# A change to a kernel

A Trainium2 kernel in raw Bass. Each change is traced through the code before it is run; then its result is given, and at the end why.

## The inputs

From the reference program:

~~~python
D_MODEL = 1024
BATCH = 1
SEQ = 512
DEPTH = 1
N_META = 16
D_CONV_GRP = D_MODEL
CONV_WIDTH = 3
CONV_HEADS = 8
SSD_HEADS = 16
SSD_HEAD_DIM = 64
D_SSD = SSD_HEADS * SSD_HEAD_DIM
SSD_GROUPS = 4
D_STATE = 128
SSD_CONV = 4
CHUNK = 128
D_MIX = D_CONV_GRP + D_SSD
SSD_XBC = D_SSD + 2 * SSD_GROUPS * D_STATE
D_IN_PROJ = 3 * D_CONV_GRP + D_SSD + SSD_XBC + SSD_HEADS
N_EXPERTS = 32
TOP_K = 4
D_FF = D_MODEL
SWIGLU_ALPHA = 1.702
SWIGLU_LIMIT = 7.0
MOE_BLOCK = 128
EPS = 1e-5
kernel_name = "hymba_conv_ssd_moe_layer"
_drawn_inputs = setup_inputs
def setup_inputs(seed: int = 0) -> dict:
    key = jax.random.key(seed)
    ks = jax.random.split(key, 24)
    f32 = jnp.float32
    nrm = lambda k, shp, s: jax.random.normal(k, shp, f32) * s
    dt = jnp.exp(jax.random.uniform(ks[9], (DEPTH, SSD_HEADS), f32)
                 * (jnp.log(0.1) - jnp.log(0.001)) + jnp.log(0.001))
    return {
        "x": nrm(ks[0], (BATCH, SEQ, D_MODEL), 1.0),
        "meta_tokens": nrm(ks[1], (N_META, D_MODEL), 1.0),
        "norm_mix_w": 1.0 + nrm(ks[2], (DEPTH, D_MODEL), 0.02),
        "w_in": nrm(ks[3], (DEPTH, D_MODEL, D_IN_PROJ), D_MODEL ** -0.5),
        "conv_short_w": nrm(ks[4], (DEPTH, CONV_WIDTH, D_CONV_GRP), CONV_WIDTH ** -0.5),
        "conv_norm_w": 1.0 + nrm(ks[5], (DEPTH, D_CONV_GRP), 0.02),
        "ssd_conv_w": nrm(ks[6], (DEPTH, SSD_CONV, SSD_XBC), SSD_CONV ** -0.5),
        "ssd_conv_b": nrm(ks[7], (DEPTH, SSD_XBC), 0.01),
        "ssd_dt_bias": dt + jnp.log(-jnp.expm1(-dt)),
        "ssd_a_log": jnp.log(jax.random.uniform(ks[8], (DEPTH, SSD_HEADS), f32, 1.0, 16.0)),
        "ssd_d": 1.0 + nrm(ks[10], (DEPTH, SSD_HEADS), 0.1),
        "ssd_norm_w": 1.0 + nrm(ks[11], (DEPTH, D_SSD), 0.02),
        "w_out": nrm(ks[12], (DEPTH, D_MIX, D_MODEL), D_MIX ** -0.5),
        "norm_ffn_w": 1.0 + nrm(ks[13], (DEPTH, D_MODEL), 0.02),
        "router_w": nrm(ks[14], (DEPTH, D_MODEL, N_EXPERTS), D_MODEL ** -0.5),
        "router_b": nrm(ks[15], (DEPTH, N_EXPERTS), 0.01),
        "w_gate_up": nrm(ks[16], (DEPTH, N_EXPERTS, D_MODEL, 2 * D_FF), D_MODEL ** -0.5),
        "b_gate_up": nrm(ks[17], (DEPTH, N_EXPERTS, 2 * D_FF), 0.01),
        "w_down": nrm(ks[18], (DEPTH, N_EXPERTS, D_FF, D_MODEL), D_FF ** -0.5),
        "b_down": nrm(ks[19], (DEPTH, N_EXPERTS, D_MODEL), 0.01),
        "norm_final_w": 1.0 + nrm(ks[20], (D_MODEL,), 0.02),
    }
def setup_inputs(seed=0):
    import zlib
    import numpy as np
    out = dict(_drawn_inputs(seed))
    spreads = {}
    factors = {'b_gate_up': 8.0, 'b_down': 8.0, 'norm_final_w': 2.946}
    for name, (base, spread) in spreads.items():
        noise = np.random.default_rng([zlib.crc32(name.encode()), seed]).standard_normal(out[name].shape)
        drawn = base * np.exp(spread * noise) if base else spread * noise
        out[name] = __import__('jax').numpy.asarray(drawn.astype(out[name].dtype))
    for name, factor in factors.items():
        out[name] = (out[name] * factor).astype(out[name].dtype)
    return out
~~~

## The kernel

This version passes the check below. Parts that the changes do not touch are left out, as marked.

~~~python
from contextlib import ExitStack
import numpy as np
import concourse.bass as bass
from concourse import mybir
F32 = mybir.dt.float32
F32R = mybir.dt.float32r
BF16 = mybir.dt.bfloat16
I32 = mybir.dt.int32
U32 = mybir.dt.uint32
ALU = mybir.AluOpType
ACT = mybir.ActivationFunctionType
AX_X = mybir.AxisListType.X
ds = bass.ds
P = 128
D = 1024
KC = D // P
META = 16
SEQ = 512
LEN = META + SEQ
TT = SEQ // P
HEADS, HD = 16, 64
GROUPS = 4
PER_GROUP = HEADS // GROUPS
XBC_TILES = 16
EXPERTS, TOPK = 32, 4
EPS = 1e-5
ALPHA, LIMIT = 1.702, 7.0
BLOCK = 96
BLOCKS_MAX = -(-SEQ // BLOCK)
CAPACITY = BLOCKS_MAX * BLOCK
LIST = 2 * EXPERTS
PAD = 4096
# ... lines 33 to 44 stand in the diff
PAR = {}
_n = 0
# ... lines 47 to 51 left out
class Steps:
    def __init__(self, eng, sem):
        self.eng, self.sem, self.before, self.n = eng, sem, 0, 0
    def done(self, ins):
        ins.then_inc(self.sem, 1)
        self.n += 1
    def settled(self):
        self.eng.wait_ge(self.sem, self.before + self.n)
    def enter(self, i, per):
        self.start, self.per = self.before + self.n, per
        self.before, self.n = i * per + self.start, 0
    def leave(self, times):
        assert self.n == self.per, (self.n, self.per)
        self.before, self.n = self.start + self.per * times, 0
def build(nc, xT_d, xrow_d, par_d, wdt_d, win_d, wout_d, rows_d, rw_d, rb_d, moe_d, bgu_d, bd_d, out_d):
    ctx = ExitStack()
    with ctx:
        def sem(name):
            return ctx.enter_context(nc.semaphore(name))
        def sb(name, shape, dt=F32):
            return ctx.enter_context(nc.sbuf_tensor(name, shape, dt))
        acs_d = nc.dram_tensor("acs_scratch", [TT, HEADS, P], F32).ap()
        n2_d = nc.dram_tensor("n2_scratch", [SEQ, D], F32).ap()
        table_d = nc.dram_tensor("slot_table", [EXPERTS * CAPACITY, 2], I32).ap()
# ... lines 76 to 91 stand in the diff
        with nc.sbuf_tensor("reg_tq", [P, 2 * 532 + 2 * LEN], F32) as reg_tq:
            pass
# ... lines 94 to 100 stand in the diff
            if len(shape) == 2:
                v = v.rearrange("p (a b) -> p a b", a=shape[0])
            if len(shape) == 3:
                v = v.rearrange("p (a b c) -> p a b c", a=shape[0], b=shape[1])
            return v
# ... lines 106 to 122 left out
        z_sb = view(reg_v, 0, 2, SEQ)
        sq_odd = view(reg_t, 0, 2, 532)
        score = view(ring, 4 * PIECE, HEADS, P)
# ... lines 126 to 157 stand in the diff
        wdt = sb("wdt", [P, KC * HEADS])
        dtk = sb("dtk", [P, (TT + 1) * 80])
        dec = sb("dec", [P, HEADS])
        ident = sb("ident", [P, P])
# ... lines 162 to 185 left out
        blocks = sb("blocks", [P, 2 * LIST + 6], I32)
        idx_next = sb("idx_next", [P, 2], I32)
# ... lines 188 to 197 stand in the diff
        nh_ready, nl_ready = sem("nh_ready"), sem("nl_ready")
        wh_ready, wl_ready = sem("wh_ready"), sem("wl_ready")
        rs_raw, rs_root = sem("rs_raw"), sem("rs_root")
        tile_done, free_a, free_b = sem("tile_done"), sem("free_a"), sem("free_b")
# ... lines 202 to 212 left out
        yz_ready, group_done, ys_ready = sem("yz_ready"), sem("group_done"), sem("ys_ready")
# ... lines 214 to 217 left out
        n2T_done, n2T_ready, logit_done, top_ready, gate_e, m_ready = (
# ... lines 219 to 233 stand in the diff
        yk_in, o_sum, o_ms, o_ready, out_out = (
# ... lines 235 to 240 left out
        B_TILES, B_USES = 6, 8
        TD_B = XBC_TILES
        TD_C = TD_B + B_USES * TT
        WT_B = XBC_TILES
        WT_C = WT_B + B_TILES * TT
        FREE_C = 1 + XBC_TILES // 2 + 4 * TT
        FREE0 = 1 + XBC_TILES // 2
# ... lines 248 to 260 stand in the diff
            return par[:, ds(PAR[name] + at, n)]
        block = ctx.enter_context(nc.Block())
        @block.sync
        def _(sp):
# ... lines 265 to 268 left out
            sp.dma_start(slot(0)[:, 0:KC * 256], win_d[0]).then_inc(w_in[0], 16)
            sp.dma_start(wdt[:, :], wdt_d).then_inc(par_in, 16)
            sp.dma_start(slot(1)[:, 0:KC * 256], win_d[1]).then_inc(w_in[1], 16)
            sp.dma_start(rw[:, :], rw_d).then_inc(router_in, 16)
            sp.dma_start(rb[:, :], rb_d).then_inc(router_in, 16)
            def hold(sem, value):
                sp.wait_ge(sem, value)
                sp.sem_inc(sp_passed, 1)
            with sp.Fori(1, A_ITER) as i:
                for s in range(2):
                    hold(wl_ready, i * A_TILES - 1 + s)
                    sp.dma_start(slot(s)[:, 0:KC * 256], win_d[ds(2 * i + s, 1)]).then_inc(w_in[s], 16)
# ... lines 281 to 295 left out
            sp.dma_start(acs_d.rearrange("c h l -> h c l"),
                         t2[0:HEADS, META:LEN].rearrange("h (c l) -> h c l", c=TT)).then_inc(acs_out, 16)
# ... lines 298 to 300 left out
            for s in range(4):
                if s < 3:
                    sp.wait_ge(wl_ready, WT_B + B_TILES * (TT - 1) + 4 + s)
                sp.dma_start(slot(s)[:, 0:KC * 256], win_d[8 + 3 * TT + s]).then_inc(w_in[s], 16)
            sp.wait_ge(y_done, TT)
            def wout(r, s):
                sp.dma_start(slot(s)[:, 0:2 * D], wout_d[r]).then_inc(w_in[s], 16)
# ... lines 308 to 312 left out
            sp.wait_ge(y_free, TT)
# ... lines 314 to 326 stand in the diff
                if m + 2 < TT:
                    sp.dma_start(x_res[:, m % 2, :], xrow_d[(m + 2) * P:(m + 3) * P, :]).then_inc(x_res_in[m % 2], 16)
                if m == 2:
                    for n in range(8):
# ... lines 331 to 333 left out
                        else:
                            q = n % SLOTS
                            sp.dma_start(slot(q), moe_d[0, q]).then_inc(w_in[q], 16)
            sp.wait_ge(list_ready, 1)
            sp.dma_start(list_d, more_i[0:EXPERTS, 0:2]).then_inc(list_out, 16)
# ... lines 339 to 364 stand in the diff
                    sp.wait_ge(o_sum, m - 2)
                rows = yk_d[0:DUMP].rearrange("(k t) d -> t k d", k=TOPK)[m * P:(m + 1) * P]
                if 0 < m < TT - 1:
                    sp.dma_start(yk[:, m % 3 * TOPK:(m % 3 + 1) * TOPK, :], rows).then_inc(yk_in[m % 3], 16)
                else:
                    for hf in range(2):
                        sp.dma_start(yk[:, 2 * hf:2 * hf + 2, :], rows[:, 2 * hf:2 * hf + 2, :]
                                     ).then_inc(yk_in[0] if hf == 0 else yk_half[m // (TT - 1)], 16)
# ... lines 373 to 377 left out
        def _(pool):
# ... lines 379 to 409 left out
            def hold(*waits):
                for sem, value in waits:
                    pool.wait_ge(sem, value)
                pool.sem_inc(pool_passed, 1)
# ... lines 414 to 430 left out
            pool.wait_ge(table_out, 16 * TT * TOPK)
            for s in n2_out:
                pool.wait_ge(s, 16 * TT // 2)
            def gather():
                g.indirect_dma_start(out=xg[0:BLOCK, :], out_offset=None, in_=n2_d,
                                     in_offset=bass.IndirectOffsetOnAxis(ap=idx_next[0:BLOCK, 0:1].bitcast(U32), axis=0),
                                     bounds_check=SEQ - 1, oob_is_err=False).then_inc(x_in, 16)
            def scatter():
                g.indirect_dma_start(out=yk_d, in_=y_sb[0:BLOCK, :], in_offset=None,
                                     out_offset=bass.IndirectOffsetOnAxis(ap=idx_prev[0:BLOCK, 1:2].bitcast(U32), axis=0),
                                     bounds_check=DUMP + BLOCK - 1, oob_is_err=False).then_inc(y_out, 16)
            pool.dma_start(idx_next[0:BLOCK, :], table_d[0:BLOCK, :]).then_inc(idx_in, 16)
            pool.wait_ge(idx_in, 16)
# ... lines 444 to 476 stand in the diff
            hold((y_out, n_blocks * 16 + 16))
        @block.scalar
        def _(act):
# ... lines 480 to 489 left out
            for c in range(KC):
                act.wait_ge(norm_ready, c + 1)
                a.copy(n_hi[:, c, :], nT[:, c, :]).then_inc(nh_ready, 1)
            def split(n, done, s, t, here=None):
                if here is not None:
                    act.wait_ge(w_in[s], here)
                if done is not None:
                    act.wait_ge(tile_done, done)
                a.copy(w_hi[:, n % 2, :], slot(s)[:, t * KC * P:(t + 1) * KC * P]).then_inc(wh_ready, 1)
# ... lines 499 to 507 left out
            for c in range(TT + 1):
                lo, hi = (0, META) if c == 0 else (META + (c - 1) * P, META + c * P)
# ... lines 510 to 567 left out
            for k in range(KC):
# ... lines 569 to 583 left out
                if g >= 2:
                    act.wait_ge(ys_ready, 2 * g - 2)
# ... lines 586 to 589 left out
            def root(m):
                act.wait_ge(h2_ready, m + 1)
                a.activation(junk, h2[:, m, :], ACT.Square, accum_out=small[:, m:m + 1]).then_inc(h2_ss, 1)
                act.wait_ge(rs_raw, GROUPS + 1 + m)
                a.activation(small[:, m:m + 1], small[:, m:m + 1], ACT.Sqrt).then_inc(rs_root, 1)
            def route(m):
                act.wait_ge(n2T_done, m + 1)
                act.wait_ge(logit_done, m)
                a.copy(n2T.rearrange("p c t -> p (c t)"),
                       bank[:, 2 * m:2 * m + 2, :].rearrange("p a b -> p (a b)")).then_inc(n2T_ready, 1)
# ... lines 600 to 611 stand in the diff
            route(1)
# ... lines 613 to 658 stand in the diff
                act.wait_ge(o_sum, m + 1)
                a.activation(junk, o_sb[m], ACT.Square, accum_out=small[:, m:m + 1]).then_inc(h2_ss, 1)
# ... lines 661 to 663 left out
        def _(dve):
# ... lines 665 to 667 left out
            def rooted(base=None):
                roots[0] += 1
                dve.wait_ge(rs_root, roots[0] if base is None else base)
# ... lines 671 to 673 left out
            for hf in range(2):
                v.tensor_scalar(t1[:, hf * HALF:(hf + 1) * HALF], pair(hf, 0, HALF), 1.0 / D, EPS, ALU.mult, ALU.add
                                ).then_inc(free[hf], 1)
# ... lines 677 to 708 left out
            for c in range(TT + 1):
                lo, hi = (0, META) if c == 0 else (META + (c - 1) * P, META + c * P)
# ... lines 711 to 737 left out
            v.tensor_tensor(xw[0:META, :, :], bank[0:META, 4:6, :].rearrange("p a (h d) -> p (a h) d", d=HD),
                            dtk[0:META, 32:48].unsqueeze(2).to_broadcast([META, HEADS, HD]), ALU.mult).then_inc(meta_x, 1)
            dve.wait_ge(meta_done, 1)
            v.tensor_copy(state.rearrange("p h d -> p (h d)"),
# ... lines 742 to 749 stand in the diff
                    return i * 4 + FREE0 + n
# ... lines 751 to 756 left out
                def head_norms(i, gated=None):
# ... lines 758 to 763 left out
                    for t in range(2):
                        yc = y_turns[:, ds(i * 2 + t, 1), :].rearrange("p o l -> p (o l)")
                        v.scalar_tensor_tensor(yc, yc, par[:, ds(i * 2 + (t + PAR["conv_norm"] - 2), 1)],
                                               sqb[:, t, 0:SEQ], ALU.mult, ALU.mult).then_inc(yc_ready, 1)
# ... lines 768 to 879 left out
            def choose(m):
# ... lines 881 to 898 left out
                v.tensor_copy(m_bf[:, m * EXPERTS:(m + 1) * EXPERTS], logit).then_inc(m_ready, 1)
# ... lines 900 to 902 left out
                gm = gates[:, m * TOPK:(m + 1) * TOPK]
                steps.done(v.tensor_scalar(gm, gm, small[:, 6:7], None, ALU.mult))
            def place(m):
# ... lines 906 to 908 left out
                steps.done(v.tensor_tensor(picked, onehot[:, m * TOPK:(m + 1) * TOPK, :],
                                           posb[:, m, :].unsqueeze(1).to_broadcast([P, TOPK, EXPERTS]), ALU.mult))
                steps.settled()
                pm = pos_f[:, m * TOPK:(m + 1) * TOPK]
# ... lines 913 to 922 stand in the diff
            place(0)
# ... lines 924 to 951 left out
            for k in range(TOPK):
                for m in range(TT):
# ... lines 954 to 956 left out
                    else:
                        ins = v.scalar_tensor_tensor(gm[:, m, :], onehot[:, c, :], gates[:, c:c + 1], gm[:, m, :],
                                                     ALU.mult, ALU.add)
# ... lines 960 to 1008 stand in the diff
                b = 2 * (m % 2)
                v.tensor_tensor(h2[:, m, :], h2[:, m, :], bank[:, b:b + 2, :].rearrange("p a b -> p (a b)"), ALU.add
# ... lines 1011 to 1038 left out
        def _(pe):
            mm = nc.tensor.matmul
# ... lines 1041 to 1071 left out
            for c in range(TT + 1):
                lo, hi = (0, META) if c == 0 else (META + (c - 1) * P, META + c * P)
# ... lines 1074 to 1089 left out
            with pe.Fori(0, TT) as i:
# ... lines 1091 to 1128 left out
                for t in range(2):
                    pe.wait_ge(sq_ready, i * 2 + (KC + 1 + t))
                    pe.wait_ge(free[t], i * 4 + FREE0 + 3)
                    mm(pair(t, 0, SEQ), ones[:, :], sqb[:, t, 0:SEQ], start=True, stop=True).then_inc(tile_done, 1)
# ... lines 1133 to 1139 left out
            for k in range(KC):
# ... lines 1141 to 1143 left out
                pe.wait_ge(free[k % 2], FREE_C + k // 2)
                for c in range(KC):
# ... lines 1146 to 1154 stand in the diff
            pe.wait_ge(state_ready, TT + 1)
# ... lines 1156 to 1164 left out
            def wout_here(r):
                pe.wait_ge(w_in[WOUT_SLOT[r]], 16 * WOUT_USE[r])
# ... lines 1167 to 1229 left out
            pe.sem_inc(out_done, 1)
# ... lines 1231 to 1233 left out
            def x_transposes(n):
                pe.wait_ge(x_in, n * 16)
                for c in range(KC):
                    ins = nc.tensor.transpose(bank[:, 6 + c // 4, (c % 4) * BLOCK:(c % 4 + 1) * BLOCK],
                                              xg[0:BLOCK, c * P:(c + 1) * P], ident[0:BLOCK, 0:BLOCK])
                ins.then_inc(xtr_done, 1)
            pe.wait_ge(gm_ready, 1)
            for m in range(TT):
                ins = nc.tensor.transpose(bank[0:EXPERTS, 5, m * P:(m + 1) * P], gm[:, m, :], ident[:, :])
            ins.then_inc(gmT_done, 1)
# ... lines 1244 to 1305 stand in the diff
            for m in range(TT):
# ... lines 1307 to 1312 left out
def kernel(**inputs):
# ... lines 1314 to 1334 left out
    w_in = a["w_in"][0]
# ... lines 1336 to 1340 left out
    win = np.stack([tiled(np.concatenate([w_in[:, m:m + P], w_in[:, n:n + P]], axis=1)) for m, n in pairs])
# ... lines 1342 to 1357 stand in the diff
    args = [nc.dram_tensor(k, x.shape, mybir.dt.from_np(x.dtype), kind="ExternalInput").ap() for k, x in arrays.items()]
    out = nc.dram_tensor("out_0", (SEQ, D), F32, kind="ExternalOutput").ap()
# ... lines 1360 to 1362 left out
~~~

## The check

Each version is built for the chip and then run in the instruction-level simulator with its race detector on. The run must end, and the outputs must be finite and agree with the reference within bounds. A version can fail by a data race, a semaphore race, a deadlock, NaN or inf, wrong values, a read of memory that it has not written, or a refusal by the build. The simulator fills memory that was never written with NaN and refuses most reads of bytes that still belong to an earlier tile.

## Change 1, to the kernel above

~~~diff
--- before.py
+++ after.py
@@ -33,12 +33,13 @@
 GU, DN = 8, 4
 PIECE = KC * 256
 PIECES = GU + DN
-BUFFERS = 3
-POOL_PIECES = (5, 10)
-N_POOL = len(POOL_PIECES)
-N_DVE = PIECES - N_POOL
+LANES, LANE = 4, 32
+OWN = 384
+BANK_FF = OWN // 2
+SHARED = 128
+Y_OWN, Y_SHARED = 768, 256
+DUMP = TOPK * SEQ
 FF_HALF = 512
-DUMP = TOPK * SEQ
 SLOTS = 6
 HALF = LEN // 2
 CHALF = (SEQ + 4) // 2
@@ -76,16 +77,19 @@
         list_d = nc.dram_tensor("block_list", [EXPERTS, 2], I32).ap()
         yk_d = nc.dram_tensor("expert_rows", [DUMP + BLOCK, D], F32).ap()
         ring = sb("ring", [P, SLOTS * PIECE])
-        reg_a = sb("reg_a", [P, XBC_TILES * LEN])
+        with nc.sbuf_tensor("reg_a", [P, XBC_TILES * LEN], F32) as reg_a:
+            pass
+        late_a = sb("late_a", [P, 7360])
+        bias_t = sb("bias_t", [P, XBC_TILES * LEN - 7360], F32R)
         with nc.sbuf_tensor("reg_vcs", [P, (2 + 2 * KC) * SEQ], F32) as reg_vcs:
             pass
-        moe_r = sb("moe_r", [P, 3200], F32R)
-        moe_f = sb("moe_f", [P, (2 + 2 * KC) * SEQ - 3200])
+        moe_f = sb("moe_f", [P, 9088])
+        sel = sb("sel", [P, P], F32R)
         reg_v, reg_cs = reg_vcs[:, 0:2 * SEQ], reg_vcs[:, 2 * SEQ:]
-        n_hi = sb("n_hi", [P, KC, LEN], F32R)
-        n_lo = sb("n_lo", [P, KC, LEN], F32R)
-        w_hi = sb("w_hi", [P, 2, KC * P], F32R)
-        w_lo = sb("w_lo", [P, 2, KC * P], F32R)
+        with (nc.sbuf_tensor("n_hi", [P, KC, LEN], F32R) as n_hi, nc.sbuf_tensor("n_lo", [P, KC, LEN], F32R) as n_lo,
+              nc.sbuf_tensor("w_hi", [P, 2, KC * P], F32R) as w_hi, nc.sbuf_tensor("w_lo", [P, 2, KC * P], F32R) as w_lo):
+            pass
+        ring2 = sb("ring2", [P, 2 * KC * LEN + 4 * KC * P])
         reg_k = sb("reg_k", [P, XBC_TILES * P])
         reg_x = sb("reg_x", [P, 2 * D])
         reg_b = sb("reg_b", [P, 2 * D])
@@ -94,7 +98,7 @@
         bias_r = sb("bias_r", [P, 2 * 532 + 2 * LEN], F32R)
         reg_t, reg_q = reg_tq[:, 0:2 * 532], reg_tq[:, 2 * 532:]
         def slot(s):
-            return ring[:, s * PIECE:(s + 1) * PIECE]
+            return ring[:, s * PIECE:(s + 1) * PIECE] if s < SLOTS else ring2[:, (s - SLOTS) * PIECE:(s - SLOTS + 1) * PIECE]
         def view(region, at, *shape):
             n = int(np.prod(shape))
             v = region[:, at:at + n]
@@ -126,32 +130,30 @@
         acs_b = view(ring, 5 * PIECE, HEADS, P)
         pk, t1, t2, t3 = (view(reg_cs, LEN * (KC + n), LEN) for n in range(4))
         pad_tile = view(reg_cs, LEN * (KC + 4), EXPERTS * CAPACITY * 2 // P).bitcast(I32)
-        h2 = view(reg_a, 0, TT, D)
+        h2 = view(late_a, 0, TT, D)
         w_ffn, w_fin = view(reg_k, 0, D), view(reg_k, D, D)
         x_res = view(reg_x, 0, 2, D)
         n2b = view(reg_b, 0, 2, D)
         n2T = view(reg_v, 0, KC, P)
-        junk = view(reg_a, 7360, D)
-        onehot = view(reg_a, 4096, TT * TOPK, EXPERTS)
-        posb = view(reg_a, 4608, TT, EXPERTS)
-        picked = view(reg_a, 4736, TOPK, EXPERTS)
-        logit = view(reg_a, 4864, EXPERTS)
-        flag = view(reg_a, 4928, EXPERTS, BLOCKS_MAX - 1)
-        cum = view(reg_a, 5120, EXPERTS * (BLOCKS_MAX - 1))
-        hit = view(reg_a, 5312, EXPERTS * (BLOCKS_MAX - 1))
-        hit2 = view(reg_a, 5504, EXPERTS * (BLOCKS_MAX - 1))
-        gm = view(reg_a, 5696, TT, EXPERTS)
-        b_down = view(reg_a, 5824, D)
-        gT = view(reg_a, 6848, TT, P)
-        xg = view(moe_f, 0, D)
+        junk = view(late_a, 5824, D)
+        onehot = view(late_a, 4096, TT * TOPK, EXPERTS)
+        posb = view(late_a, 4608, TT, EXPERTS)
+        picked = view(late_a, 4736, TOPK, EXPERTS)
+        logit = view(late_a, 4864, EXPERTS)
+        flag = view(late_a, 4928, EXPERTS, BLOCKS_MAX - 1)
+        cum = view(late_a, 5120, EXPERTS * (BLOCKS_MAX - 1))
+        hit = view(late_a, 5312, EXPERTS * (BLOCKS_MAX - 1))
+        hit2 = view(late_a, 5504, EXPERTS * (BLOCKS_MAX - 1))
+        gm = view(late_a, 5696, TT, EXPERTS)
+        b_down = view(reg_x, 0, D)
+        gT = view(late_a, 6848, TT, P)
+        xg = view(moe_f, 5120, D)
         y_sb = view(moe_f, 1024, D)
-        glu, sig, lin, actv = (view(moe_f, 2048 + n * FF_HALF, FF_HALF) for n in range(4))
-        x_hi, x_lo, act_hi, act_lo = (view(moe_r, n * KC * BLOCK, KC, BLOCK) for n in range(4))
-        sel = view(moe_r, 4 * KC * BLOCK, BLOCK)
-        bias_raw = reg_tq[0:64, 0:2 * D]
-        bias_hl = bias_r[0:64, 0:2 * D]
-        parts = [[t[:, :, :].rearrange("p c l -> p (c l)") for t in pair_] for pair_ in ((n_hi, w_hi), (n_lo, w_lo))]
-        wp_hi, wp_lo = ([part[0][:, 0:2 * D], part[0][:, 2 * D:4 * D], part[1][:, 0:2 * D]] for part in parts)
+        xT = view(moe_f, 2048, KC, BLOCK)
+        actT = [view(moe_f, 2816 + n * OWN, 3, P) for n in range(2)]
+        glu, sig, lin, actv = (view(moe_f, 3584 + n * OWN, 2, BANK_FF) for n in range(4))
+        N_BIAS = 4 * 2 * BANK_FF
+        bias_raw = reg_tq[:, 0:N_BIAS]
         yk = view(ring, 0, 3 * TOPK, D)
         o_sb = [view(r, n * D, D) for r in (reg_b, reg_x) for n in range(2)]
         par = sb("par", [P, PAR_W])
@@ -188,10 +190,11 @@
         idx_now = sb("idx_now", [P, 2], I32)
         idx_prev = sb("idx_prev", [P, 2], I32)
         sel_of = sb("sel_of", [P, EXPERTS])
+        sel_lane = sb("sel_lane", [P, P])
         bank = ctx.enter_context(nc.psum_tensor("bank", [P, 8, 512], F32))
         xT_in = [sem(f"xT_in{n}") for n in range(4)]
         par_in, rows_in, router_in = sem("par_in"), sem("rows_in"), sem("router_in")
-        w_in = [sem(f"w_in{s}") for s in range(SLOTS)]
+        w_in = [sem(f"w_in{s}") for s in range(PIECES)]
         consts = sem("consts")
         table_filled, acs_out, acs_in = sem("table_filled"), sem("acs_out"), sem("acs_in")
         sq_ready, sq_used, norm_ready = sem("sq_ready"), sem("sq_used"), sem("norm_ready")
@@ -219,15 +222,13 @@
             sem("n2T_done"), sem("n2T_ready"), sem("logit_done"), sem("top_ready"), sem("gate_e"), sem("m_ready"))
         rank_done, pos_ready, table_out, list_ready, list_out, list_in = (
             sem("rank_done"), sem("pos_ready"), sem("table_out"), sem("list_ready"), sem("list_out"), sem("list_in"))
-        idx_in, idx_moved, x_in, xtr_done, xh_ready, xT_ready = (
-            sem("idx_in"), sem("idx_moved"), sem("x_in"), sem("xtr_done"), sem("xh_ready"), sem("xT_ready"))
-        sel_base, sel_ready, bias_in, bias_temp, bias_ready = (
-            sem("sel_base"), sem("sel_ready"), sem("bias_in"), sem("bias_temp"), sem("bias_ready"))
-        hi_ready, lo_dve, lo_pool, hi_used, piece_used = (
-            sem("hi_ready"), sem("lo_dve"), sem("lo_pool"), sem("hi_used"), sem("piece_used"))
-        gu_free, glu_ready, sig_ready, act_ready = (
-            sem("gu_free"), sem("glu_ready"), sem("sig_ready"), sem("act_ready"))
-        atr_done, ah_ready, al_ready = sem("atr_done"), sem("ah_ready"), sem("al_ready")
+        idx_in, idx_moved, x_in, xtr_done, xT_ready = (
+            sem("idx_in"), sem("idx_moved"), sem("x_in"), sem("xtr_done"), sem("xT_ready"))
+        sel_ready, bias_in, bias_high, bias_ready = (
+            sem("sel_ready"), sem("bias_in"), sem("bias_high"), sem("bias_ready"))
+        piece_used, gu_free, glu_ready, sig_ready, act_ready = (
+            sem("piece_used"), sem("gu_free"), sem("glu_ready"), sem("sig_ready"), sem("act_ready"))
+        atr_done, actT_ready = sem("atr_done"), sem("actT_ready")
         y_ready, y_out, y_room = sem("y_ready"), sem("y_out"), sem("y_room")
         bd_in, gm_ready, gmT_done, gmT_ready, bias_done, bias_added = (
             sem("bd_in"), sem("gm_ready"), sem("gmT_done"), sem("gmT_ready"), sem("bias_done"), sem("bias_added"))
@@ -248,13 +249,9 @@
         WOUT_SLOT = [4, 5, 0, 1, 2, 3, 4, 5]
         WOUT_USE = [1, 1, 10, 10, 6, 2, 2, 2]
         LAST_TILE = [2, 3, 4, 5, 6, 7, 0, 1]
-        HELD = [11, 11, 6, 2, 2, 2]
+        HELD = [11, 11, 6, 2, 2, 2] + [0] * (PIECES - SLOTS)
         Z_AT = [(0, 0), (1, 0), (0, 1), (1, 1), (2, 0), (2, 1), (3, 0), (3, 1)]
         Z_USE = [9, 9, 5, 1]
-        def dve_count(q):
-            return sum(n not in POOL_PIECES for n in range(q + 1))
-        def pool_count(q):
-            return sum(n in POOL_PIECES for n in range(q + 1))
         def pair(k, hf, n):
             return bank[:, 2 * (k % 2) + hf, 0:n]
         def col(name, at, n=1):
@@ -314,13 +311,14 @@
             sp.dma_start(reg_k[:, :], rows_d).then_inc(rows_in, 16)
             for m in range(2):
                 sp.dma_start(x_res[:, m, :], xrow_d[m * P:(m + 1) * P, :]).then_inc(x_res_in[m], 16)
-            sp.dma_start(b_down[0:EXPERTS, :], bd_d).then_inc(bd_in, 16)
-            sp.wait_ge(ys_ready, 2 * GROUPS)
-            for n in range(2):
-                sp.dma_start(bias_raw[n * EXPERTS:(n + 1) * EXPERTS, :], bgu_d).then_inc(bias_in, 16)
             for r in (6, 7):
                 sp.wait_ge(wout_used, r - 5)
                 wout(r, WOUT_SLOT[r])
+            sp.wait_ge(ys_ready, 2 * GROUPS)
+            sp.dma_start(bias_raw, bgu_d).then_inc(bias_in, 16)
+            sp.wait_ge(tile_done, TD_C + KC)
+            for q in range(SLOTS, PIECES):
+                sp.dma_start(slot(q), moe_d[0, q]).then_inc(w_in[q], 16)
             for m in range(TT):
                 sp.wait_ge(n2_ready, m + 1)
                 sp.dma_start(n2_d[m * P:(m + 1) * P, :], n2b[:, m % 2, :]).then_inc(n2_out[m % 2], 16)
@@ -339,26 +337,20 @@
             sp.wait_ge(list_out, 16)
             sp.dma_start(blocks[0:1, 2 * EXPERTS:2 * LIST],
                          list_d.rearrange("(o q) t -> o (q t)", o=1)).then_inc(list_in, 16)
-            def pieces(j, e, first):
-                for q in range(first, PIECES):
-                    back, before = (j, q - SLOTS) if q >= SLOTS else (j - 1, q + PIECES - SLOTS)
-                    if before in POOL_PIECES:
-                        hold(lo_pool, back * N_POOL + pool_count(before))
-                    else:
-                        hold(lo_dve, back * N_DVE + dve_count(before))
-                    sp.dma_start(slot(q % SLOTS), moe_d[ds(e, 1), q].rearrange("o p w -> (o p) w")
-                                 ).then_inc(w_in[q % SLOTS], 16)
-            pieces(0, 0, SLOTS)
+            def pieces(j, e):
+                for q in range(PIECES):
+                    hold(piece_used, j * PIECES + (q + 2 - PIECES))
+                    sp.dma_start(slot(q), moe_d[ds(e, 1), q].rearrange("o p w -> (o p) w")).then_inc(w_in[q], 16)
             with sp.Fori(1, EXPERTS) as j:
-                pieces(j, j, 0)
+                pieces(j, j)
             sp.wait_ge(list_in, 16)
             n_blocks = sp.value_load(blocks[0:1, 2 * LIST + 4:2 * LIST + 5], min_val=EXPERTS, max_val=LIST - 1)
             with sp.If(n_blocks > EXPERTS):
                 with sp.Fori(EXPERTS, n_blocks) as j:
                     e = sp.value_load(blocks[0:1, ds(2 * j + 1, 1)], min_val=0, max_val=EXPERTS - 1)
-                    pieces(j, e, 0)
-            hold(lo_dve, n_blocks * N_DVE)
-            hold(lo_pool, n_blocks * N_POOL)
+                    pieces(j, e)
+            hold(piece_used, n_blocks * PIECES + 1)
+            sp.dma_start(b_down[0:EXPERTS, :], bd_d).then_inc(bd_in, 16)
             hold(y_out, n_blocks * 16 + 16)
             for m in range(TT):
                 if m >= 3:
@@ -444,33 +436,22 @@
             gather()
             pool.wait_ge(list_in, 16)
             n_blocks = pool.value_load(blocks[0:1, 2 * LIST + 4:2 * LIST + 5], min_val=EXPERTS, max_val=LIST - 1)
-            pool.wait_ge(sel_base, 1)
-            g.tensor_copy(sel[0:64, :], sel_of[0:64, 0:1].to_broadcast([64, BLOCK])).then_inc(sel_ready, 1)
             pool.wait_ge(x_in, 16)
             steps.done(g.tensor_copy(idx_now[0:BLOCK, :], idx_next[0:BLOCK, :]))
             steps.settled()
             pool.sem_inc(y_room, 1)
             with pool.Fori(0, n_blocks) as j:
-                def low(q):
-                    hold((hi_ready, j * PIECES + q + 1), (piece_used, j * PIECES + q + 1))
-                    g.tensor_tensor(wp_lo[q % BUFFERS], slot(q % SLOTS), wp_hi[q % BUFFERS].bitcast(F32), ALU.subtract
-                                    ).then_inc(lo_pool, 1)
                 base = pool.value_load(blocks[0:1, ds(2 * j + 2, 1)], min_val=0, max_val=EXPERTS * CAPACITY - BLOCK)
                 pool.dma_start(idx_next[0:BLOCK, :], table_d[ds(base, BLOCK), :]).then_inc(idx_in, 16)
                 hold((idx_in, j * 16 + 32), (xtr_done, j + 1))
                 gather()
                 hold((y_ready, j + 1))
                 scatter()
-                hold((hi_used, j * PIECES + BUFFERS + 1))
-                e = pool.value_load(blocks[0:1, ds(2 * j + 3, 1)], min_val=0, max_val=EXPERTS - 1)
-                g.tensor_copy(sel[0:64, :], sel_of[0:64, ds(e, 1)].to_broadcast([64, BLOCK])).then_inc(sel_ready, 1)
                 hold((y_out, j * 16 + 16), (x_in, j * 16 + 32))
                 pool.sem_inc(y_room, 1)
                 g.tensor_copy(idx_prev[0:BLOCK, :], idx_now[0:BLOCK, :]).then_inc(idx_moved, 1)
                 hold((idx_moved, j * 2 + 1))
                 g.tensor_copy(idx_now[0:BLOCK, :], idx_next[0:BLOCK, :]).then_inc(idx_moved, 1)
-                for q in POOL_PIECES:
-                    low(q)
                 hold((idx_moved, j * 2 + 2))
             hold((y_ready, n_blocks + 1))
             scatter()
@@ -600,12 +581,21 @@
                 act.wait_ge(top_ready, m + 1)
                 a.activation(gates[:, m * TOPK:(m + 1) * TOPK], top[:, 0:TOPK], ACT.Exp, bias=small[:, 4:5],
                              accum_out=small[:, 5:6]).then_inc(gate_e, 1)
-            act.wait_ge(bias_in, 32)
-            act.wait_ge(piece_used, BUFFERS)
-            a.copy(wp_hi[0][0:64, :], bias_raw).then_inc(bias_temp, 1)
-            act.wait_ge(bias_temp, 1)
-            a.copy(bias_hl[0:EXPERTS, :], wp_hi[0][0:EXPERTS, :].bitcast(F32)).then_inc(bias_ready, 1)
+            act.wait_ge(bias_in, 16)
+            for n in range(LANES):
+                rows = slice(n * EXPERTS, (n + 1) * EXPERTS)
+                if n % 2 == 0:
+                    a.copy(bias_r[rows, 0:N_BIAS], bias_raw[rows, :]).then_inc(bias_ready, 1)
+            def bias_rest(half):
+                cols = slice(half * (N_BIAS // 2), (half + 1) * (N_BIAS // 2))
+                if half:
+                    act.wait_ge(bias_ready, 4)
+                for n in (1, 3):
+                    rows = slice(n * EXPERTS, (n + 1) * EXPERTS)
+                    a.copy(bias_t[rows, 0:N_BIAS // 2], bias_raw[rows, cols]).then_inc(bias_high, 1)
+            bias_rest(0)
             root(0)
+            bias_rest(1)
             root(1)
             route(0)
             root(2)
@@ -613,46 +603,24 @@
             route(2)
             root(3)
             route(3)
-            def x_transposed(n):
-                act.wait_ge(xtr_done, n)
-                a.copy(x_hi.rearrange("p (a c) t -> p a (c t)", a=2), bank[:, 6:8, 0:4 * BLOCK]).then_inc(xh_ready, 1)
-            def y_evict(count):
-                act.wait_ge(piece_used, count * PIECES - PIECES + BUFFERS)
-                act.wait_ge(y_room, count)
-                a.copy(y_sb[0:BLOCK, :], bank[0:BLOCK, 4:6, :].rearrange("p a b -> p (a b)")).then_inc(y_ready, 1)
             act.wait_ge(gmT_done, 1)
             a.copy(gT[0:EXPERTS].rearrange("p m t -> p (m t)"), bank[0:EXPERTS, 5, :]).then_inc(gmT_ready, 1)
-            x_transposed(1)
+            def y_evict(count):
+                act.wait_ge(piece_used, count * PIECES - PIECES)
+                act.wait_ge(y_room, count)
+                y = bank[:, 4:6, :].rearrange("p a b -> p (a b)")
+                for t in range(3):
+                    a.copy(y_sb[t * LANE:(t + 1) * LANE, Y_OWN:], y[3 * LANE:, t * Y_SHARED:(t + 1) * Y_SHARED])
+                a.copy(y_sb[0:BLOCK, 0:Y_OWN], y[0:BLOCK, 0:Y_OWN]).then_inc(y_ready, 1)
             act.wait_ge(list_in, 16)
             n_blocks = act.value_load(blocks[0:1, 2 * LIST + 4:2 * LIST + 5], min_val=EXPERTS, max_val=LIST - 1)
             with act.Fori(0, n_blocks) as j:
-                def high(q):
-                    act.wait_ge(w_in[q % SLOTS], j * 32 + 16 * (HELD[q % SLOTS] + 1 + q // SLOTS))
-                    act.wait_ge(piece_used, j * PIECES + q + 1)
-                    a.copy(wp_hi[q % BUFFERS], slot(q % SLOTS)).then_inc(hi_ready, 1)
-                def gate(h):
+                y_evict(j + 1)
+                for h in range(2):
                     act.wait_ge(glu_ready, j * 2 + h + 1)
-                    a.activation(sig[0:BLOCK, :], glu[0:BLOCK, :], ACT.Sigmoid, scale=ALPHA).then_inc(sig_ready, 1)
-                def act_transposed(h):
+                    a.activation(sig, glu, ACT.Sigmoid, scale=ALPHA).then_inc(sig_ready, 1)
                     act.wait_ge(atr_done, j * 2 + h + 1)
-                    a.copy(act_hi[:, 4 * h:4 * h + 4, :].rearrange("p c t -> p (c t)"), bank[:, 6 + h, 0:4 * BLOCK]
-                           ).then_inc(ah_ready, 1)
-                high(0)
-                high(1)
-                y_evict(j + 1)
-                for q in range(2, 6):
-                    high(q)
-                gate(0)
-                high(6)
-                high(7)
-                act_transposed(0)
-                high(8)
-                high(9)
-                gate(1)
-                high(10)
-                act_transposed(1)
-                high(11)
-                x_transposed(j + 2)
+                    a.copy(actT[h].rearrange("p c t -> p (c t)"), bank[:, 6 + h, 0:OWN]).then_inc(actT_ready, 1)
             y_evict(n_blocks + 1)
             a.activation(small[:, 7:8], ones[:, 0:1], ACT.Sqrt).then_inc(rs_root, 1)
             for m in range(TT):
@@ -742,8 +710,11 @@
                           bank[:, 4:6, :].rearrange("p a b -> p (a b)")).then_inc(state_ready, 1)
             dve.wait_ge(table_filled, 16)
             dve.wait_ge(consts, 12)
-            v.tensor_tensor(sel_of[0:64, :], ident[0:64, 0:EXPERTS], ident[0:64, EXPERTS:2 * EXPERTS], ALU.add
-                            ).then_inc(sel_base, 1)
+            steps.done(v.tensor_reduce(sel_of[:, :], ident[:, :].rearrange("p (a e) -> p e a", a=LANES), AX_X, ALU.add))
+            steps.done(v.memset(sel_lane[:, :], 0.0))
+            steps.settled()
+            steps.done(v.memset(sel_lane[0:2 * EXPERTS, 0:3 * LANE], 1.0))
+            steps.done(v.memset(sel_lane[2 * EXPERTS:, 3 * LANE:], 1.0))
             with dve.Fori(0, TT) as i:
                 steps.enter(i, 12)
                 def freed(n):
@@ -913,10 +884,16 @@
                 steps.done(v.tensor_reduce(pm, picked, AX_X, ALU.add))
                 steps.settled()
                 v.tensor_copy(pos_i[:, m * TOPK:(m + 1) * TOPK], pm).then_inc(pos_ready, 1)
-            dve.wait_ge(bias_temp, 1)
-            v.tensor_tensor(bias_hl[EXPERTS:64, :], bias_raw[EXPERTS:64, :], wp_hi[0][EXPERTS:64, :].bitcast(F32),
-                            ALU.subtract).then_inc(bias_ready, 1)
+            def bias_low(half):
+                cols = slice(half * (N_BIAS // 2), (half + 1) * (N_BIAS // 2))
+                for n in range(2):
+                    rows = slice((2 * n + 1) * EXPERTS, (2 * n + 2) * EXPERTS)
+                    dve.wait_ge(bias_high, 2 * half + n + 1)
+                    v.tensor_tensor(bias_r[rows, cols], bias_raw[rows, cols], bias_t[rows, 0:N_BIAS // 2].bitcast(F32),
+                                    ALU.subtract).then_inc(bias_ready, 1)
+            bias_low(0)
             residual(0)
+            bias_low(1)
             residual(1)
             choose(0)
             residual(2)
@@ -960,49 +937,36 @@
                 steps.done(ins)
                 steps.settled()
             dve.sem_inc(gm_ready, 1)
-            def x_low(n):
-                dve.wait_ge(xh_ready, n)
-                v.tensor_tensor(x_lo.rearrange("p (a c) t -> p a (c t)", a=2), bank[:, 6:8, 0:4 * BLOCK],
-                                x_hi.rearrange("p (a c) t -> p a (c t)", a=2).bitcast(F32), ALU.subtract
-                                ).then_inc(xT_ready, 1)
+            def choose_bias(e):
+                v.tensor_scalar(sel[:, :], sel_lane[:, :], sel_of[:, ds(e, 1)], None, ALU.mult).then_inc(sel_ready, 1)
+            def x_transposed(n):
+                dve.wait_ge(xtr_done, n)
+                for half in (1, 0):
+                    v.tensor_copy(xT[:, 4 * half:4 * half + 4, :].rearrange("p c t -> p (c t)"),
+                                  bank[:, 6 + half, 0:4 * BLOCK]).then_inc(xT_ready, 1)
             dve.sem_inc(gu_free, 2)
-            x_low(1)
+            steps.settled()
+            choose_bias(0)
+            x_transposed(1)
             dve.wait_ge(list_in, 16)
             n_blocks = dve.value_load(blocks[0:1, 2 * LIST + 4:2 * LIST + 5], min_val=EXPERTS, max_val=LIST - 1)
             with dve.Fori(0, n_blocks) as j:
                 steps.enter(j, 2)
-                def low(q):
-                    dve.wait_ge(hi_ready, j * PIECES + q + 1)
-                    dve.wait_ge(piece_used, j * PIECES + q + 1)
-                    v.tensor_tensor(wp_lo[q % BUFFERS], slot(q % SLOTS), wp_hi[q % BUFFERS].bitcast(F32), ALU.subtract
-                                    ).then_inc(lo_dve, 1)
                 def swiglu(h):
-                    dve.wait_ge(piece_used, j * PIECES + 4 * h + 4 + BUFFERS)
-                    v.tensor_scalar(glu[0:BLOCK, :], bank[0:BLOCK, 2 * h, :], LIMIT, None, ALU.min).then_inc(glu_ready, 1)
-                    v.tensor_scalar(lin[0:BLOCK, :], bank[0:BLOCK, 2 * h + 1, :], -LIMIT, LIMIT, ALU.max, ALU.min
-                                    ).then_inc(gu_free, 1)
+                    dve.wait_ge(piece_used, j * PIECES + 4 * h + 5)
+                    gate, up = (bank[:, 2 * h:2 * h + 2, n * BANK_FF:(n + 1) * BANK_FF] for n in range(2))
+                    v.tensor_scalar(glu, gate, LIMIT, None, ALU.min).then_inc(glu_ready, 1)
+                    v.tensor_scalar(lin, up, -LIMIT, LIMIT, ALU.max, ALU.min).then_inc(gu_free, 1)
                     dve.wait_ge(gu_free, j * 2 + h + 3)
-                    steps.done(v.scalar_tensor_tensor(lin[0:BLOCK, :], lin[0:BLOCK, :], 1.0, glu[0:BLOCK, :],
-                                                      ALU.add, ALU.mult))
+                    steps.done(v.scalar_tensor_tensor(lin, lin, 1.0, glu, ALU.add, ALU.mult))
                     steps.settled()
                     dve.wait_ge(sig_ready, j * 2 + h + 1)
-                    v.tensor_tensor(actv[0:BLOCK, :], lin[0:BLOCK, :], sig[0:BLOCK, :], ALU.mult).then_inc(act_ready, 1)
-                def act_low(h):
-                    dve.wait_ge(ah_ready, j * 2 + h + 1)
-                    v.tensor_tensor(act_lo[:, 4 * h:4 * h + 4, :].rearrange("p c t -> p (c t)"), bank[:, 6 + h, 0:4 * BLOCK],
-                                    act_hi[:, 4 * h:4 * h + 4, :].rearrange("p c t -> p (c t)").bitcast(F32),
-                                    ALU.subtract).then_inc(al_ready, 1)
-                for q in range(5):
-                    low(q)
+                    v.tensor_tensor(actv, lin, sig, ALU.mult).then_inc(act_ready, 1)
                 swiglu(0)
-                low(6)
-                act_low(0)
-                for q in range(7, 10):
-                    low(q)
+                e = dve.value_load(blocks[0:1, ds(2 * j + 3, 1)], min_val=0, max_val=EXPERTS - 1)
+                choose_bias(e)
                 swiglu(1)
-                act_low(1)
-                low(11)
-                x_low(j + 2)
+                x_transposed(j + 2)
                 steps.leave(n_blocks)
             for m in range(TT):
                 dve.wait_ge(bias_done, m + 1)
@@ -1146,9 +1110,6 @@
                     ins = mm3(pair(k, 0, SEQ), k, c, META, SEQ)
                 ins.then_inc(tile_done, 1)
             group_squares(2)
-            pe.wait_ge(tile_done, TD_C + KC)
-            pe.sem_inc(hi_used, BUFFERS)
-            pe.sem_inc(piece_used, BUFFERS)
             pe.wait_ge(free_a, FREE_C + 4)
             pe.wait_ge(free_b, FREE_C + 4)
             pe.wait_ge(y_free, TT)
@@ -1244,62 +1205,71 @@
             pe.wait_ge(list_in, 16)
             n_blocks = pe.value_load(blocks[0:1, 2 * LIST + 4:2 * LIST + 5], min_val=EXPERTS, max_val=LIST - 1)
             x_transposes(1)
-            pe.wait_ge(bias_ready, 2)
+            pe.wait_ge(bias_ready, 6)
+            pe.sem_inc(piece_used, 1)
             with pe.Fori(0, n_blocks) as j:
-                def products(q, x, w, u, stop):
-                    for hf in range(2):
-                        if q < GU:
-                            c, out = q % 4 * 2 + u, bank[0:BLOCK, q // 4 * 2 + hf, :]
-                            first = False
-                        else:
-                            c, out = (q - GU) * 2 + u, bank[0:BLOCK, 4 + hf, :]
-                            first = c == 0 and x is act_hi and w is wp_hi
-                        ins = mm(out, x[:, c, :], w[q % BUFFERS][:, u * D + hf * 512:u * D + (hf + 1) * 512],
-                                 start=first, stop=stop)
+                def gate_up(q, u):
+                    h, c = q // 4, q % 4 * 2 + u
+                    w = slot(q)[:, u * D:(u + 1) * D]
+                    shared = w[:, 2 * OWN:].rearrange("p (g f) -> p g f", g=2)
+                    last = c == KC - 1
+                    for k in range(2):
+                        for t in range(3):
+                            mm(bank[t * LANE:(t + 1) * LANE, 2 * h + k, 0:OWN], xT[:, c, t * LANE:(t + 1) * LANE],
+                               w[:, k * OWN:(k + 1) * OWN], start=False, stop=last, skip_group_check=True)
+                        out = bank[3 * LANE:, 2 * h + k, 0:OWN].rearrange("p (g f) -> p g f", g=2)
+                        for t in range(3):
+                            lo, hi = max(t * SHARED, k * BANK_FF), min((t + 1) * SHARED, (k + 1) * BANK_FF)
+                            if lo < hi:
+                                ins = mm(out[:, :, lo - k * BANK_FF:hi - k * BANK_FF], xT[:, c, t * LANE:(t + 1) * LANE],
+                                         shared[:, :, lo - t * SHARED:hi - t * SHARED], start=False, stop=last,
+                                         skip_group_check=True)
                     return ins
-                def piece(q, between=None):
-                    hi, lo = (x_hi, x_lo) if q < GU else (act_hi, act_lo)
-                    pe.wait_ge(hi_ready, j * PIECES + q + 1)
+                def down(q, u):
+                    h, c = (q - GU) // 2, (q - GU) % 2 * 2 + u
+                    w = slot(q)[:, u * D:(u + 1) * D]
+                    first, last = q == GU and u == 0, q == PIECES - 1 and u == 1
+                    def act(t):
+                        return actT[h][:, c, t * LANE:(t + 1) * LANE] if c < 3 else actT[h][:, t, 3 * LANE:]
+                    for k, (lo, hi) in enumerate(((0, 512), (512, Y_OWN))):
+                        for t in range(3):
+                            mm(bank[t * LANE:(t + 1) * LANE, 4 + k, 0:hi - lo], act(t), w[:, lo:hi],
+                               start=first, stop=last, skip_group_check=True)
+                        for t in ((0, 1), (2,))[k]:
+                            ins = mm(bank[3 * LANE:, 4 + k, t % 2 * Y_SHARED:(t % 2 + 1) * Y_SHARED], act(t), w[:, Y_OWN:],
+                                     start=first and t != 1, stop=last, skip_group_check=True)
+                    return ins
+                def piece(q):
+                    pe.wait_ge(w_in[q], j * 16 + 16 * (HELD[q] + 1))
                     for u in range(2):
-                        products(q, hi, wp_hi, u, False)
-                        ins = products(q, lo, wp_hi, u, False)
-                        if u == 0 and between is not None:
-                            between()
-                    ins.then_inc(hi_used, 1)
-                    if q in POOL_PIECES:
-                        pe.wait_ge(lo_pool, j * N_POOL + pool_count(q))
-                    else:
-                        pe.wait_ge(lo_dve, j * N_DVE + dve_count(q))
-                    for u in range(2):
-                        ins = products(q, hi, wp_lo, u, q in (3, 7, 11) and u == 1)
+                        ins = gate_up(q, u) if q < GU else down(q, u)
                     ins.then_inc(piece_used, 1)
-                    return ins
                 def act_transposes(h):
                     pe.wait_ge(act_ready, j * 2 + h + 1)
-                    for c in range(4):
-                        ins = nc.tensor.transpose(bank[:, 6 + h, c * BLOCK:(c + 1) * BLOCK],
-                                                  actv[0:BLOCK, c * P:(c + 1) * P], ident[0:BLOCK, 0:BLOCK])
+                    for c in range(3):
+                        ins = nc.tensor.transpose(bank[:, 6 + h, c * P:(c + 1) * P],
+                                                  actv.rearrange("p a f -> p (a f)")[:, c * P:(c + 1) * P], ident[:, :])
                     ins.then_inc(atr_done, 1)
-                pe.wait_ge(xT_ready, j + 1)
+                pe.wait_ge(xT_ready, j * 2 + 2)
                 pe.wait_ge(sel_ready, j + 1)
                 pe.wait_ge(gu_free, j * 2 + 2)
                 for b in range(4):
-                    h, hf = b // 2, b % 2
-                    mm(bank[0:BLOCK, b, :], sel[0:64, :], bias_hl[:, hf * D + h * 512:hf * D + (h + 1) * 512],
-                       start=True, stop=False)
-                for q in range(4):
-                    piece(q)
-                for q in range(4, 6):
+                    mm(bank[:, b, 0:OWN], sel[:, :], bias_r[:, b * OWN:(b + 1) * OWN], start=True, stop=False,
+                       skip_group_check=True)
+                for q in range(6):
                     piece(q)
                 act_transposes(0)
-                for q in range(6, 8):
-                    piece(q)
-                pe.wait_ge(al_ready, j * 2 + 1)
+                piece(6)
+                piece(7)
+                pe.wait_ge(actT_ready, j * 2 + 1)
+                x_transposes(j + 2)
+                pe.wait_ge(y_ready, j + 1)
                 piece(8)
-                piece(9, lambda: act_transposes(1))
-                pe.wait_ge(al_ready, j * 2 + 2)
+                pe.wait_ge(xT_ready, j * 2 + 3)
+                act_transposes(1)
+                piece(9)
+                pe.wait_ge(actT_ready, j * 2 + 2)
                 piece(10)
-                x_transposes(j + 2)
                 piece(11)
             pe.wait_ge(gmT_ready, 1)
             pe.wait_ge(bd_in, 16)
@@ -1342,16 +1312,25 @@
     wdt = chunks(w_in[:, 6 * D:6 * D + HEADS]).reshape(P, -1)
     wout = a["w_out"][0].reshape(8, 2, P, D).transpose(0, 2, 1, 3).reshape(8, P, 2 * D)
     rows = np.broadcast_to(np.concatenate([a["norm_ffn_w"][0], a["norm_final_w"]]), (P, 2 * D))
+    def lanes(w):
+        g = w.reshape(w.shape[:-1] + (2, 2, FF_HALF)).swapaxes(-3, -2)
+        parts = [g[..., 0:BANK_FF], g[..., BANK_FF:OWN], g[..., OWN:]]
+        return [x.reshape(x.shape[:-2] + (-1,)) for x in parts]
     moe = np.zeros((EXPERTS, PIECES, P, PIECE), np.float32)
-    wgu = a["w_gate_up"][0].reshape(EXPERTS, 4, 2, P, 2, 2, 512)
-    moe[:, :GU].reshape(EXPERTS, 2, 4, P, 2, 2, 512)[...] = wgu.transpose(0, 5, 1, 3, 2, 4, 6)
+    wgu = np.concatenate(lanes(a["w_gate_up"][0]), axis=-1).reshape(EXPERTS, 4, 2, P, 2, D)
+    moe[:, :GU].reshape(EXPERTS, 2, 4, P, 2, D)[...] = wgu.transpose(0, 4, 1, 3, 2, 5)
     wdn = a["w_down"][0].reshape(EXPERTS, DN, 2, P, D)
     moe[:, GU:].reshape(EXPERTS, DN, P, 2, D)[...] = wdn.transpose(0, 1, 3, 2, 4)
+    own0, own1, shared = lanes(a["b_gate_up"][0])
+    own = np.stack([own0, own1], axis=2).reshape(EXPERTS, -1)
+    turns = np.tile(shared.reshape(EXPERTS, 2, 2, 1, SHARED), (1, 1, 1, 3, 1)).reshape(EXPERTS, 2, 2, 2, BANK_FF)
+    turns = turns.swapaxes(2, 3).reshape(EXPERTS, -1)
+    bgu = np.concatenate([own, own, turns, turns], axis=0)
     arrays = {
         "xT": chunks(tokens.T), "xrow": x, "par": par, "wdt": wdt, "w_in": win, "w_out": wout, "rows": rows,
         "router_w": chunks(a["router_w"][0]).reshape(P, -1),
         "router_b": np.broadcast_to(a["router_b"][0], (P, EXPERTS)), "moe": moe,
-        "b_gate_up": a["b_gate_up"][0], "b_down": a["b_down"][0],
+        "b_gate_up": bgu, "b_down": a["b_down"][0],
     }
     arrays = {f"in_{k}": np.ascontiguousarray(x) for k, x in arrays.items()}
     nc = bacc.Bacc("TRN2", target_bir_lowering=False, num_devices=1)
~~~

### Trace

1. Hunks in order.
 - Constants: BUFFERS, POOL_PIECES and N_POOL go; LANES/LANE, OWN=384, BANK_FF=192, SHARED=128, Y_OWN=768 and Y_SHARED=256 come.
 - Buffers: late_a and bias_t over reg_a; moe_f and sel over reg_vcs; ring2 over n_hi/n_lo/w_hi/w_lo; slots 6..11 in ring2; new views xT, actT, glu and others; b_down moves to reg_x; sel_lane is new.
 - Semaphores: twelve w_in; the hi/lo family is removed; bias_high is new.
 - SP: bias_raw load, slots 6..11, `pieces` held on piece_used, late b_down.
 - Pool: low() and sel work removed.
 - ACT: bias copies, y_evict, sigmoid and actT copies.
 - DVE: sel_of, sel_lane, bias_low, choose_bias, x_transposed, swiglu.
 - PE: piece_used starts at 1, column-tiled gate_up and down, new order of transposes.
 - Host: lane layout of weights and biases.

2. Overlays. ring2 holds 2*8*528+4*1024 = 12544 words, and six pieces take 12288. late_a 7360 + bias_t 1088 = 8448 = 16*528. moe_f 9088 + sel 128 = 9216 = 18*512. In moe_f: y_sb 1024..2048, xT ..2816, actT ..3584, glu/sig/lin/actv ..5120, xg 5120..6144. No overlap. Net growth is sel_lane, 512 bytes a partition; the whole total cannot be formed.

3. Are slots 6..11 filled while PE still reads n_hi? SP waits `tile_done, TD_C + KC` = 56, the same count the removed PE lines used before releasing those bytes to ACT. PE matmuls complete in program order, so the reads have ended.

4. Weight waits. Block 0, q=6: `j * 16 + 16 * (HELD[q] + 1)` = 16, met by the SP preload. Slot 0: HELD 11 gives 192, then 208 for block 1. Each slot now takes one load per block, which agrees.

5. Bias. ACT rounds lanes 0 and 2 in place (bias_ready 2). bias_rest(0) fills bias_t at partitions 32 and 96, and DVE subtracts, giving bias_ready 4. bias_rest(1) waits 4 before overwriting bias_t; DVE waits bias_high 3 and 4; the final count is 6, which PE awaits. Inputs share a quadrant. sel_of[p,e] is 1 where p%32==e, sel_lane opens rows 0..63 to columns 0..95 and the rest to 96..127, so own hi+lo and turns hi+lo are added to the right lanes. `steps.settled()` precedes choose_bias(0).

6. Can choose_bias overwrite sel under a read? It follows swiglu(0), which waited piece_used 12j+5, after block j's bias matmuls on PE. Ordered.

7. gate_up layout. The host packs own0|own1|shared as 384+384+256. For k=0, lane 3 takes t=0 (0..128) and t=1 (128..192); for k=1, t=1 (192..256) and t=2 (256..384). The bias matmul with start=True wrote columns 0..383 in all quadrants, so the later start=False products add. Output partitions 0/32/64/96 are legal column tiles.

8. down. In bank 4, quadrant 3, t=0 starts and clears the bits over that bank × quadrant; t=1 with start=False then finds clear bits and overwrites columns 256..511. This is the first-matmul-only idiom the Trainium skill's PSUM page gives for two groups sharing a bank and quadrant. Bank 5, t=2 starts itself. act(t) for c=3 reads actT[h][:, t, 96:], which is token lane t's shared ff. Consistent.

9. Banks 6 and 7. act_transposes(0) follows xT_ready 2j+2. x_transposes(j+2) follows actT_ready 2j+1, and bank 7 was released by actT_ready 2j of the previous trip. act_transposes(1) waits xT_ready 2j+3, which is the half=1 copy, bank 7. xT is rewritten only after xtr_done j+2, behind piece 7. All closed by those waits.

10. piece_used offsets. `pe.sem_inc(piece_used, 1)` runs once, then each piece adds 1. After piece q of block j the value is 12j+q+2. SP for j=1, q=0 waits 2: piece 0 of block 0 done. swiglu(0) waits 5: pieces 0..3 done. The SP tail waits 12n+1: all done. These three agree on an offset of 1.

11. Does y_evict use that offset? Earlier: `act.wait_ge(piece_used, count * PIECES - PIECES + BUFFERS)` with an initial 3. Now: `act.wait_ge(piece_used, count * PIECES - PIECES)`. Count=2 (trip j=1, evicting block 0) waits 12. The value is 12 after piece 10 and 13 after piece 11. So the wait passes with piece 11 of block 0 still to run, and piece 11 accumulates into banks 4 and 5, which y_evict copies.

12. Is piece 11 ordered by something else? ACT's preceding wait is atr_done 2, before piece 9. y_room 2 comes from Pool after `(y_out, 16), (x_in, 32)`, the gather and scatter of trip 0; that gather needs xtr_done 1, the scatter y_ready 1. Neither follows piece 11. In the other direction, PE awaits `y_ready, j + 1` only before piece 8, so piece 11 of block 0 awaits y_ready 1, not the second eviction. Hence ACT's reads of `bank[:, 4:6, :]` and PE's writes in piece 11 are unordered.

13. The same gap recurs in middle trips (j=16: wait 192, needed 193) and in y_evict(n_blocks+1), which waits 12n where SP's own hold asks 12n+1. Count=1 waits 0; it evicts no block's result.

14. Remaining places. The b_down load into reg_x follows piece_used 12n+1, and PE waits bd_in. glu, sig and actv reuse is closed by sig_ready, ACT's glu_ready waits, `steps.settled()` and the piece_used waits. The steps count of 2 per trip matches the two scalar_tensor_tensor calls. No cycle appears: y_evict(j+1) leads trip j, and Pool's gather of trip j needs xtr_done j+1, not y_ready j+1.

15. Weighing. The certain fault is the missing 1 in y_evict's wait: ACT may read banks 4 and 5 while piece 11 is writing the same bank and quadrants. The PSUM page counts that as a collision, and the race detector should see the unordered pair from the second eviction on. Partial sums could give wrong values as well, but the race is met first. Forecast: a data race between ACT's y_evict and PE's last down piece.

Verdict before the run: it fails with a data race (chance of passing: 4 in 100).

### Result

The version failed with a data race.

~~~text
PsumBankConflict: PSUM bank conflict (core 0): Activation READ(bank) and the earlier PE WRITE(bank) both use PSUM bank 4, partitions 96-127, and nothing orders them: the earlier instruction is PE instruction #2652 and engine Activation is only synchronized with PE instructions through #2647.
Prior Instruction I-3739 :  PE Matmult out=[dt.float32@bank_set+395520:[[4096, 32], [1, 256]]] in=[dt.float32@ring2_set+11008:[[12544, 128], [1, 256]], dt.float32@moe_f_set+3488:[[9088, 128], [1, 32]]] start_tensor_calc=False stop_tensor_calc=False tile_size=(128, 32) tile_position=(0, 96) 
Current Instruction I-1084 : ACT TensorCopy wait:S[y_room]>=R[Activation_tmp_1076] out=[dt.float32@moe_f_set+1792:[[9088, 32], [1, 256]]] in=[dt.float32@bank_set+395264:[[4096, 32], [1, 256]]] 
~~~

## Trying a fix

Steps 11 to 13 found it. In bank 4, PE #2652 reads ring2 word 11008, slot 11, u=0: piece 11, five matmuls past #2647, where piece 10's count ends. `y_evict` must wait one count more; its final call shares the line.

~~~diff
--- before.py
+++ after.py
@@ -607,5 +607,5 @@
             a.copy(gT[0:EXPERTS].rearrange("p m t -> p (m t)"), bank[0:EXPERTS, 5, :]).then_inc(gmT_ready, 1)
             def y_evict(count):
-                act.wait_ge(piece_used, count * PIECES - PIECES)
+                act.wait_ge(piece_used, count * PIECES - PIECES + 1)
                 act.wait_ge(y_room, count)
                 y = bank[:, 4:6, :].rearrange("p a b -> p (a b)")
~~~

With the added 1, the second eviction waits 13, which only piece 11 of block 0 supplies, and the last waits 12n+1, the total. The first waits 1, given before the PE loop without need of that eviction, so no cycle arises. The next block's piece 8 still awaits `y_ready`. No space changes. The remaining risk is a later fault in values or in the output tail that the race hid; the printed lane layout and tail appear consistent. Chance of passing: 87 in 100.

The patched version passed the check.

The run confirms the added 1: the simulator finds no race in any eviction, the final one included, and the values agree; the patched version was not run on a chip. The patch cures the fault, since the wait now counts the last piece of the block being evicted. It gives up no part of the change except the unsafe overlap of the eviction with piece 11. No other printed `piece_used` wait needs mending.

## Why change 1 failed

The Trainium skill's PSUM page decides the rule: two engines that access one bank × 32-partition quadrant at the same time collide, even at disjoint columns as here. In the passing kernel the start was `pe.sem_inc(piece_used, BUFFERS)` and the wait in `y_evict` added `BUFFERS`, 3 on both sides; the change set the start to 1 and dropped the term from the wait. A chip could be harmed: error 1004 and wrong read data where the accesses overlap in time, or a partial sum where the copy comes before piece 11 has ended.

The trace in hindsight. Step 11 decided it and step 12 ruled out the other orderings; both hold. Step 13's final `y_evict(n_blocks+1)` follows from the code, but the failing run stopped at its first report, likely an earlier eviction, so that instance was not shown; the same repaired line serves it. Step 2 left the whole space total open, and the simulated run shows that the version built. The patched version, which differs from the failing one only in this wait, settles within the simulator that the bias, layout, bank 6/7 and shared-bank `start` reasoning of steps 5 to 9 hid no reported fault; on the chip those are not run.

To carry over. When a change alters the initial value of a counting semaphore, recompute every wait on it, in each engine, against the value after the last producer that the wait must cover.
